# A change to a kernel

A Trainium2 kernel in Tile for eight cores. Each change is traced through the code before it is run; then its result is given, and at the end why.

## The inputs

From the reference program:

~~~python
D_MODEL = 1024
BATCH = 1
SEQ = 1024
DEPTH = 1
N_ATTN_HEADS = 8
ATTN_HEAD_DIM = 64
ATTN_WIDTH = N_ATTN_HEADS * ATTN_HEAD_DIM
N_REC_HEADS = 4
REC_HEAD_DIM = 128
REC_WIDTH = N_REC_HEADS * REC_HEAD_DIM
D_MIX = ATTN_WIDTH + REC_WIDTH
IN_COLS = 3 * ATTN_WIDTH + N_ATTN_HEADS + 4 * REC_WIDTH
SPLIT_POINTS = (ATTN_WIDTH, 2 * ATTN_WIDTH, 3 * ATTN_WIDTH,
                3 * ATTN_WIDTH + N_ATTN_HEADS,
                3 * ATTN_WIDTH + N_ATTN_HEADS + REC_WIDTH,
                3 * ATTN_WIDTH + N_ATTN_HEADS + 2 * REC_WIDTH,
                3 * ATTN_WIDTH + N_ATTN_HEADS + 3 * REC_WIDTH)
D_FF = 2816
CONV_WIDTH = 3
FOX_BLOCK = 128
HGRN_CHUNK = 64
LN_EPS = 1e-5
RMS_EPS = 1e-6
DEEPNORM_ALPHA = (2.0 * DEPTH) ** 0.25
DEEPNORM_BETA = (8.0 * DEPTH) ** -0.25
kernel_name = 'hybrid_fox_hgrn2_deepnorm'
_drawn_inputs = setup_float32
def setup_float32(seed: int = 0) -> dict:
    key = jax.random.key(0)
    ks = jax.random.split(key, 17)
    def nrm(k, shape, scale):
        return jax.random.normal(k, shape, jnp.float32) * scale
    col_scale = jnp.concatenate([
        jnp.ones((2 * ATTN_WIDTH,), jnp.float32),
        jnp.full((ATTN_WIDTH,), DEEPNORM_BETA, jnp.float32),
        jnp.ones((N_ATTN_HEADS + 2 * REC_WIDTH,), jnp.float32),
        jnp.full((REC_WIDTH,), DEEPNORM_BETA, jnp.float32),
        jnp.ones((REC_WIDTH,), jnp.float32)])
    return {
        'x': nrm(ks[0], (BATCH, SEQ, D_MODEL), 1.0),
        'ln_emb_g': 1.0 + nrm(ks[1], (D_MODEL,), 0.05),
        'ln_emb_b': nrm(ks[2], (D_MODEL,), 0.02),
        'w_in': nrm(ks[3], (DEPTH, D_MODEL, IN_COLS), D_MODEL ** -0.5) * col_scale,
        'fox_f_bias': 1.0 + nrm(ks[4], (DEPTH, N_ATTN_HEADS), 0.1),
        'fox_norm_g': 1.0 + nrm(ks[5], (DEPTH, ATTN_WIDTH), 0.05),
        'hgrn_lower_bounds': nrm(ks[6], (DEPTH, REC_WIDTH), 0.1),
        'hgrn_norm_g': 1.0 + nrm(ks[7], (DEPTH, REC_WIDTH), 0.05),
        'w_o': nrm(ks[8], (DEPTH, D_MIX, D_MODEL), D_MIX ** -0.5 * DEEPNORM_BETA),
        'ln_mix_g': 1.0 + nrm(ks[9], (DEPTH, D_MODEL), 0.05),
        'ln_mix_b': nrm(ks[10], (DEPTH, D_MODEL), 0.02),
        'w_up': nrm(ks[11], (DEPTH, D_MODEL, 2 * D_FF), D_MODEL ** -0.5 * DEEPNORM_BETA),
        'conv_w': nrm(ks[12], (DEPTH, CONV_WIDTH, 2 * D_FF), CONV_WIDTH ** -0.5),
        'conv_b': nrm(ks[13], (DEPTH, 2 * D_FF), 0.02),
        'w_down': nrm(ks[14], (DEPTH, D_FF, D_MODEL), D_FF ** -0.5 * DEEPNORM_BETA),
        'ln_ffn_g': 1.0 + nrm(ks[15], (DEPTH, D_MODEL), 0.05),
        'ln_ffn_b': nrm(ks[16], (DEPTH, D_MODEL), 0.02),
    }
def setup_float32(seed=0):
    import zlib
    import numpy as np
    out = dict(_drawn_inputs(seed))
    spreads = {}
    factors = {'fox_f_bias': 3.291,
     'fox_norm_g': 3.367,
     'hgrn_norm_g': 5.851,
     'ln_mix_b': 2.9,
     'conv_b': 8.0,
     'ln_ffn_b': 2.86}
    for name, (base, spread) in spreads.items():
        noise = np.random.default_rng([zlib.crc32(name.encode()), seed]).standard_normal(out[name].shape)
        drawn = base * np.exp(spread * noise) if base else spread * noise
        out[name] = __import__('jax').numpy.asarray(drawn.astype(out[name].dtype))
    for name, factor in factors.items():
        out[name] = (out[name] * factor).astype(out[name].dtype)
    return out
def setup_inputs():
    return {k: jnp.asarray(v).astype(jnp.bfloat16) for k, v in setup_float32(0).items()}
~~~

## The kernel

This version passes the check below.

~~~python
import numpy as np
import ml_dtypes
from concourse import mybir, bass
from concourse.libnrt import PhysicalAddress, get_dma_mask_from_physical, logical_to_physical_core_id, TRN2_NUM_CORES_PER_NODE
from concourse.kernels.custom_comms.operand import DstId, remote_transfer
AF = mybir.ActivationFunctionType
ALU = mybir.AluOpType
AX = mybir.AxisListType
BF = mybir.dt.bfloat16
F32 = mybir.dt.float32
U8 = mybir.dt.uint8
G = [list(range(8))]
NODE = TRN2_NUM_CORES_PER_NODE
ALPHA = 2.0 ** 0.25
NEG = -1e30
def input_shard_spec():
    return {"x": (None, ("core_a", "core_b", "hbm"), None)}
def _tables():
    bf = ml_dtypes.bfloat16
    p = np.arange(128)
    ident = np.eye(128, dtype=np.float32)
    m_qk = np.where(p[None, :] > p[:, None], NEG, 0.0)
    m_kq = np.where(p[None, :] < p[:, None], NEG, 0.0)
    ones = np.ones((128, 128))
    cbf = np.concatenate([ident, m_qk, m_kq, ones, ones / 128.0, ones / 1024.0], axis=1).astype(bf)
    tri = (p[:, None] <= p[None, :]).astype(np.float32)
    cf = np.concatenate([tri, np.ones((128, 128), np.float32)], axis=1)
    s, t = p[:, None], p[None, :]
    lv = []
    for h in (16, 8):
        lv.append((s // (2 * h) == t // (2 * h)) & (s % (2 * h) < h) & (t % (2 * h) >= h))
    lv.append((s // 8 == t // 8) & (s <= t))
    lmask = np.concatenate(lv, axis=1).astype(np.uint8)
    core = np.zeros((8, 128, 4), np.float32)
    vmask = np.zeros((2, 128, 128), np.uint8)
    vfill = np.zeros((2, 128, 128), np.float32)
    for par in range(2):
        vmask[par][:, par * 64:par * 64 + 64] = 1
        vfill[par][:, (1 - par) * 64] = 1.0
    for r in range(8):
        par = r % 2
        core[r, par * 64:par * 64 + 64, 0] = 1.0
        core[r, par * 64:par * 64 + 64, 1] = 0.125
        core[r, (1 - par) * 64, 1] = 1e-3
        core[r, :, 2] = par
        core[r, :, 3] = 1.0 if r else 0.0
    return cbf, cf, lmask, core, vmask, vfill.astype(bf)
def after(tc, inst, target, sync=True):
    cls = mybir.DependencyClass.Sync if sync else mybir.DependencyClass.NoSync
    tc.add_manual_dep(inst.ins, target.ins.name, mybir.DependencyInfo(cls, mybir.DependencyReason.DATA), reason="order")
def kernel(tc, ins, outs):
    nc = tc.nc
    V, S, T, P, D = nc.vector, nc.scalar, nc.tensor, nc.gpsimd, nc.sync
    x = ins["x"]
    w_in = ins["w_in"][0].rearrange("(k p) c -> p k c", p=128)
    out = outs[0]
    pid = nc.partition_id()
    h2 = pid // 2
    par = pid % 2
    cbf_n, cf_n, lm_n, core_n, vm_n, vf_n = _tables()
    t_cbf = nc.inline_tensor(cbf_n, name="t_cbf")
    t_cf = nc.inline_tensor(cf_n, name="t_cf")
    t_lm = nc.inline_tensor(lm_n, name="t_lm")
    t_core = nc.inline_tensor(core_n, name="t_core")
    t_vm = nc.inline_tensor(vm_n, name="t_vm")
    t_vf = nc.inline_tensor(vf_n, name="t_vf")
    with tc.sbuf_pool(name="pers", bufs=1) as pp:
        wup = pp.tile([128, 8, 5632], BF, name="wup")
        wo = pp.tile([128, 8, 1024], BF, name="wo")
        xn = [pp.tile([128, 8, 4, 128], BF, name=f"xn{i}", tag=f"xn{i}") for i in range(2)]
        xr = pp.tile([128, 8, 132], BF, name="xr")
        cb = pp.tile([128, 768], BF, name="cb")
        cvec = pp.tile([128, 34], F32, name="cvec")
        ctap = pp.tile([128, 176], F32, name="ctap")
        ctab = pp.tile([128, 4], F32, name="ctab")
        epst = pp.tile([128, 4], F32, name="epst")
        ident, mqk, mkq = cb[:, 0:128], cb[:, 128:256], cb[:, 256:384]
        ones_b, ones128, ones1024 = cb[:, 384:512], cb[:, 512:640], cb[:, 640:768]
        V.memset(epst[:, 0:1], 1e-5)
        V.memset(epst[:, 1:2], 1e-6)
        V.memset(epst[:, 2:3], 1e-5 / ALPHA ** 2)
        V.memset(epst[:, 3:4], 1.0)
        S.preload_act_table_set("natural_log_exp_and_others")
        with tc.sbuf_pool(name="ph1", bufs=1) as p1:
            xs = p1.tile([128, 1024], BF, name="xs", tag="probs", bufs=3)
            vr = p1.tile([16, 128], BF, name="vr")
            vr2 = p1.tile([18, 128], BF, name="vr2")
            tr0 = p1.tile([88, 128], BF, name="tr0")
            tr1 = p1.tile([88, 128], BF, name="tr1")
            wqk = p1.tile([128, 8, 128], BF, name="wqk")
            wv = p1.tile([128, 8, 72], BF, name="wv")
            wr = p1.tile([128, 4, 8, 128], BF, name="wr")
            fbb = p1.tile([128, 1], BF, name="fbb")
            fb = p1.tile([128, 1], F32, name="fb")
            cf = p1.tile([128, 256], F32, name="cf")
            lmask = p1.tile([128, 3, 128], U8, name="lmask")
            vaug = p1.tile([128, 8, 128], BF, name="vaug")
            for i in range(2):
                D.dma_start(out=xs[:, i * 512:(i + 1) * 512], in_=x[0][:, i * 512:(i + 1) * 512])
            S.dma_start(out=cb[:, 0:128], in_=t_cbf[:, 0:128])
            S.dma_start(out=vr[0:8, :], in_=ins["ln_emb_g"].rearrange("(k p) -> k p", p=128))
            S.dma_start(out=vr[8:16, :], in_=ins["ln_emb_b"].rearrange("(k p) -> k p", p=128))
            for i, base in ((1, 2056), (0, 1544), (3, 3080)):
                D.dma_start(out=wr[:, i], in_=w_in[:, :, bass.ds(h2 * 128 + base, 128)])
            D.dma_start(out=cb[:, 128:768], in_=t_cbf[:, 128:768])
            D.dma_start(out=ctab[:], in_=t_core[bass.ds(pid, 1)].rearrange("o p c -> (o p) c"))
            xT = [p1.tile([128, 4, 128], BF, name=f"xT{i}") for i in range(2)]
            with tc.psum_pool(name="ps0", bufs=1) as ps0:
                pv = ps0.tile([128, 16], BF, name="pv")
                st = p1.tile([128, 2, 6], F32, name="st")
                mv = p1.tile([128, 2], F32, name="mv")
                rs = p1.tile([128, 1], F32, name="rs")
                xh = p1.tile([128, 1024], BF, name="xh", tag="probs", bufs=3)
                for i in range(2):
                    V.bn_stats(st[:, i, :], xs[:, i * 512:(i + 1) * 512])
                V.bn_aggr(mv[:], st[:])
                S.activation(rs[:], mv[:, 1:2], AF.Ln, bias=epst[:, 0:1])
                rsi = S.activation(rs[:], rs[:], AF.Exp, scale=-0.5)
                sgt = S.preload_act_table_set("sigmoid_and_others")
                after(tc, sgt, rsi, sync=False)
                T.transpose(pv[:], vr[:], ident[0:16, 0:16])
                V.tensor_copy(cvec[:, 0:16], pv[:])
                for hh in range(2):
                    V.tensor_scalar(xh[:, hh * 512:(hh + 1) * 512], xs[:, hh * 512:(hh + 1) * 512], mv[:, 0:1], rs[:], ALU.subtract, ALU.mult)
                    pt = ps0.tile([128, 4, 128], BF, name=f"pt{hh}")
                    for k in range(4):
                        T.transpose(pt[:, k, :], xh[:, (hh * 4 + k) * 128:(hh * 4 + k + 1) * 128], ident)
                    for k in range(4):
                        kk_ = hh * 4 + k
                        if k % 2:
                            gate_act = S.activation(xT[hh][:, k, :], pt[:, k, :], AF.Identity, bias=cvec[:, 8 + kk_:9 + kk_], scale=cvec[:, kk_:kk_ + 1])
                        else:
                            gate_mm = V.tensor_scalar(xT[hh][:, k, :], pt[:, k, :], cvec[:, kk_:kk_ + 1], cvec[:, 8 + kk_:9 + kk_], ALU.mult, ALU.add)
                pwarm = ps0.tile([128, 512], F32, name="pwarm")
                for i in range(11):
                    wm = T.matmul(pwarm[:], lhsT=ident, rhs=xh[:, 0:512], start=True, stop=True)
                    after(tc, wm, gate_act)
            P.memset(vaug[:], 0.0)
            P.memset(vaug[:, :, bass.ds(64 - par * 64, 1)], 1.0)
            gfox = p1.tile([128, 1], F32, name="gfox")
            PT = p1.tile([128, 4, 128], BF, name="PT")
            P.memset(PT[:], 0.0)
            qa = p1.tile([128, 1024], BF, name="qa")
            ka = p1.tile([128, 1024], BF, name="ka")
            P.memset(qa[64:96, :], 0.0)
            P.memset(qa[64:67, :], 1.0)
            P.memset(ka[64:96, :], 0.0)
            P.memset(ka[96:97, :], 1.0)
            rmask = p1.tile([128, 4, 128], F32, name="rmask")
            P.memset(rmask[:], 1.0)
            P.memset(rmask[:, :, 0:1], 0.0)
            def lateload(dst, src):
                after(tc, D.dma_start(out=dst, in_=src), gate_mm)
            lateload(wv[:, :, 0:64], w_in[:, :, bass.ds(pid * 64 + 1024, 64)])
            lateload(wv[:, :, 64:72], w_in[:, :, 1536:1544])
            lateload(fbb[:], ins["fox_f_bias"][:, bass.ds(pid, 1)].partition_broadcast(128).rearrange("p a b -> p (a b)"))
            lateload(wqk[:, :, 0:64], w_in[:, :, bass.ds(pid * 64, 64)])
            lateload(wqk[:, :, 64:128], w_in[:, :, bass.ds(pid * 64 + 512, 64)])
            lateload(cf[:], t_cf[:, :])
            lateload(wr[:, 2], w_in[:, :, bass.ds(h2 * 128 + 2568, 128)])
            lateload(vr2[16:17, :], ins["fox_norm_g"][0].rearrange("(k p) -> k p", p=128)[bass.ds(h2, 1), :])
            lateload(vr2[17:18, :], ins["hgrn_norm_g"][0].rearrange("(k p) -> k p", p=128)[bass.ds(h2, 1), :])
            lateload(vr2[0:8, :], ins["ln_mix_g"][0].rearrange("(k p) -> k p", p=128))
            lateload(vr2[8:16, :], ins["ln_mix_b"][0].rearrange("(k p) -> k p", p=128))
            lateload(lmask[:], t_lm[:, :].rearrange("p (l c) -> p l c", l=3))
            lateload(tr0[:], ins["conv_w"][0, 0:2].rearrange("j (t c) -> (j t) c", c=128))
            lateload(tr1[0:44, :], ins["conv_w"][0, 2].rearrange("(t c) -> t c", c=128))
            lateload(tr1[44:88, :], ins["conv_b"][0].rearrange("(t c) -> t c", c=128))
            with tc.collective(replica_groups=G, shared_outs=[xn[0][:], xn[1][:]], sems=2) as cc:
                for i in range(2):
                    cc.remote_dma_broadcast_einops(xn[i][:], xT[i][:], remote_sem=cc.sems[i], repeat="R p k s -> S p R k s")
                for i in range(2):
                    cc.wait_inc(cc.sems[i], 16, acquire=[xn[i][:]])
            Lf = p1.tile([128, 512], F32, name="Lf")
            vrec = p1.tile([128, 4, 128], BF, name="vrec")
            silq = p1.tile([128, 512], BF, name="silq")
            kk = p1.tile([128, 512], BF, name="kk")
            gate = p1.tile([128, 512], BF, name="gate")
            lf = p1.tile([128, 8], F32, name="lf")
            zf = p1.tile([128, 8], F32, name="zf")
            fsend = p1.tile([128, 8, 132], BF, name="fsend")
            rsend = p1.tile([128, 8, 68], BF, name="rsend")
            rrecv = pp.tile([128, 8, 68], BF, name="rrecv")
            frecv = pp.tile([128, 8, 132], BF, name="frecv")
            with tc.psum_pool(name="psA", bufs=1, reuse_waits="tile") as psA:
                BUFS = {"h": 2, "s1": 2, "s2": 2, "pO": 1, "sm": 1}
                def bank(tag, shape=(128, 512), dt=F32):
                    return psA.tile(list(shape), dt, name="bk_" + tag, tag=tag, bufs=BUFS[tag])
                def half_rows(k):
                    return xn[k // 4][:, bass.ds(par * 4, 4), k % 4, :]
                pr = [bank("h"), bank("h"), bank("s1")]
                pq = [bank("s1"), bank("s2")]
                for kh_ in range(2):
                    for i, wi in enumerate((1, 0, 3)):
                        for k in range(kh_ * 4, kh_ * 4 + 4):
                            T.matmul(pr[i][:].rearrange("p (r s) -> p r s", r=4), lhsT=wr[:, wi, k, :], rhs=half_rows(k), start=k == 0, stop=k == 7)
                e_f = p1.tile([128, 512], F32, name="e_f", tag="e_", bufs=2)
                S.activation(e_f[:], pr[0][:], AF.Exp, scale=-1.0)
                V.tensor_scalar(e_f[:], e_f[:], 4.85e8, None, ALU.min)
                S.activation(Lf[:], e_f[:], AF.Ln, bias=1.0)
                bp = p1.tile([128, 4, 128], F32, name="bp")
                bpf = bp[:].rearrange("p c t -> p (c t)")
                V.tensor_tensor_scan(bpf, rmask[:].rearrange("p c t -> p (c t)"), Lf[:], 0.0, ALU.mult, ALU.add)
                s_f = p1.tile([128, 512], F32, name="s_f", tag="e_", bufs=2)
                S.activation(s_f[:], Lf[:], AF.Exp, scale=-1.0)
                V.tensor_tensor(kk[:], e_f[:], s_f[:], ALU.mult)
                e_q = p1.tile([128, 512], F32, name="e_q", tag="g_", bufs=2)
                S.activation(e_q[:], pr[1][:], AF.Exp, scale=-1.0)
                P.tensor_scalar(e_q[:], e_q[:], 1e18, None, ALU.min)
                S.activation(e_q[:], e_q[:], AF.Ln, bias=1.0)
                S.activation(e_q[:], e_q[:], AF.Exp, scale=-1.0)
                V.tensor_tensor(silq[:], pr[1][:], e_q[:], ALU.mult)
                e_g = p1.tile([128, 512], F32, name="e_g", tag="g_", bufs=2)
                S.activation(e_g[:], pr[2][:], AF.Exp, scale=-1.0)
                P.tensor_scalar(e_g[:], e_g[:], 1e18, None, ALU.min)
                S.activation(e_g[:], e_g[:], AF.Ln, bias=1.0)
                S.activation(e_g[:], e_g[:], AF.Exp, scale=-1.0)
                V.tensor_tensor(gate[:], pr[2][:], e_g[:], ALU.mult)
                V.tensor_copy(fb[:], fbb[:])
                for b in range(2):
                    pv = bank("pO" if b else "sm", (128, 4, 72))
                    for i in range(4):
                        t = b * 4 + i
                        for k in range(8):
                            T.matmul(pv[:, i, :], lhsT=xn[k // 4][:, t, k % 4, :], rhs=wv[:, k, :], start=k == 0, stop=k == 7)
                    V.tensor_scalar(zf[:, b * 4:b * 4 + 4], pv[:, :, bass.ds(pid + 64, 1)].rearrange("p t o -> p (t o)"), fb[:, 0:1], None, ALU.add)
                    V.tensor_copy(vaug[:, b * 4:b * 4 + 4, bass.ds(par * 64, 64)], pv[:, :, 0:64])
                az = p1.tile([128, 8], F32, name="az")
                V.scalar_tensor_tensor(az[:], zf[:], -1.0, zf[:], ALU.mult, ALU.min)
                ei = S.activation(az[:], az[:], AF.Exp)
                S.activation(az[:], az[:], AF.Ln, bias=1.0)
                V.scalar_tensor_tensor(lf[:], zf[:], 0.0, az[:], ALU.min, ALU.subtract)
                lpre = p1.tile([128, 8], F32, name="lpre")
                V.memset(lpre[:, 0:1], 0.0)
                V.tensor_tensor_scan(lpre[:, 1:8], rmask[:, 0, 1:8], lf[:, 0:7], 0.0, ALU.mult, ALU.add)
                pcs = bank("sm", (128, 8))
                T.matmul(pcs[:], lhsT=cf[:, 0:128], rhs=lf[:], start=True, stop=False)
                T.matmul(pcs[:], lhsT=cf[:, 128:256], rhs=lpre[:], start=False, stop=True)
                c3 = p1.tile([128, 8, 3], BF, name="c3")
                cr = p1.tile([128, 8], F32, name="cr")
                V.tensor_scalar(c3[:, :, 0], pcs[:], -1.0, None, ALU.mult)
                V.scalar_tensor_tensor(cr[:], pcs[:], -1.0, c3[:, :, 0], ALU.mult, ALU.subtract)
                V.tensor_copy(c3[:, :, 1], cr[:])
                V.tensor_tensor(c3[:, :, 2], cr[:], c3[:, :, 1], ALU.subtract)
                for b in range(2):
                    pcr = bank("s2")
                    for t in range(4):
                        T.matmul(pcr[0:3, t * 128:(t + 1) * 128], lhsT=c3[:, b * 4 + t, :], rhs=ident, start=True, stop=True)
                    S.copy(ka[64:67, b * 512:(b + 1) * 512], pcr[0:3, :])
                for n in range(2):
                    for k in range(8):
                        T.matmul(pq[n][:].rearrange("p (r s) -> p r s", r=4), lhsT=wqk[:, k, :], rhs=xn[k // 4][:, n * 4:n * 4 + 4, k % 4, :], start=k == 0, stop=k == 7)
                for n in range(2):
                    S.activation(qa[0:64, n * 512:(n + 1) * 512], pq[n][0:64, :], AF.Copy, scale=0.125)
                    S.copy(ka[0:64, n * 512:(n + 1) * 512], pq[n][64:128, :])
                pvr = bank("s2", (128, 4, 128))
                for st_ in range(4):
                    for k in range(8):
                        T.matmul(pvr[:, st_, :], lhsT=xn[k // 4][:, bass.ds(par * 4 + st_, 1), k % 4, :].rearrange("p o s -> p (o s)"), rhs=wr[:, 2, k, :], start=k == 0, stop=k == 7)
                S.copy(vrec[:], pvr[:])
                wu = ins["w_up"][0].rearrange("(k p) c -> p k c", p=128)
                wor = ins["w_o"][0].rearrange("(k p) c -> p k c", p=128)
                stream = []
                def load(dst, src, gate_inst):
                    d = D.dma_start(out=dst, in_=src)
                    if gate_inst is not None:
                        after(tc, d, gate_inst)
                    if len(stream) >= 3:
                        after(tc, d, stream[-3])
                    stream.append(d)
                def load_up(g, gate_inst):
                    for half in range(2):
                        c0 = half * 2816 + g * 256
                        load(wup[:, :, c0:c0 + 256], wu[:, :, c0:c0 + 256], gate_inst)
                for i in range(4):
                    load(wo[:, 2 * i:2 * i + 2, :], wor[:, 2 * i:2 * i + 2, :], gate_mm)
                for g in range(6):
                    load_up(g, gate_mm)
                eb = p1.tile([128, 4, 128], F32, name="eb")
                S.activation(eb[:], bp[:], AF.Exp, scale=-1.0)
                qh = p1.tile([128, 4, 128], BF, name="qh")
                q4 = silq[:].rearrange("p (c t) -> p c t", c=4)
                k4 = kk[:].rearrange("p (c t) -> p c t", c=4)
                kh = p1.tile([128, 4, 128], BF, name="kh")
                d0 = p1.tile([128, 512], F32, name="D", tag="D", bufs=3)
                e0 = p1.tile([128, 512], BF, name="E", tag="E", bufs=3)
                P.tensor_tensor(d0[:].rearrange("p (c t) -> p c t", c=4), bp[:], bp[:, :, 127:128].to_broadcast([128, 4, 128]), ALU.subtract)
                S.activation(e0[:], d0[:], AF.Exp)
                V.tensor_tensor(kh[:], k4, e0[:].rearrange("p (c t) -> p c t", c=4), ALU.mult)
                pkt = bank("h", (128, 4, 128), BF)
                for c in range(4):
                    T.transpose(pkt[:, c, :], kh[:, c, :], ident)
                khT = p1.tile([128, 4, 128], BF, name="khT")
                S.copy(khT[:], pkt[:])
                pU = bank("h", (128, 4, 128))
                for c in range(4):
                    T.matmul(pU[:, c, :], lhsT=khT[:, c, :], rhs=vrec[:, c, :], start=True, stop=True)
                Sf = p1.tile([128, 3, 128], F32, name="Sf")
                Sb = p1.tile([128, 4, 128], BF, name="Sb")
                V.tensor_copy(Sf[:, 0, :], pU[:, 0, :])
                for c in range(1, 4):
                    V.scalar_tensor_tensor(Sf[:, c, :] if c < 3 else Sb[:, 3, :], Sf[:, c - 1, :], eb[:, c, 127:128], pU[:, c, :], ALU.mult, ALU.add)
                P.tensor_copy(Sb[:, 0:3, :], Sf[:])
                P.tensor_tensor(qh[:], q4, eb[:], ALU.mult)
                ep = p1.tile([128, 4], F32, name="ep")
                V.memset(ep[:, 0:1], 1.0)
                for c in range(1, 4):
                    V.tensor_tensor(ep[:, c:c + 1], ep[:, c - 1:c], eb[:, c - 1, 127:128], ALU.mult)
                qf = p1.tile([128, 4, 128], BF, name="qf")
                P.tensor_tensor(qf[:], qh[:], ep[:].unsqueeze(2).to_broadcast([128, 4, 128]), ALU.mult)
                Sall = p1.tile([128, 8, 128], BF, name="Sall")
                Sx = p1.tile([128, 128], BF, name="Sx")
                with tc.collective(replica_groups=G, shared_outs=[Sall[:]], sems=1) as cc:
                    cc.remote_dma_broadcast_einops(Sall[:], Sb[:, 3, :], remote_sem=cc.sems[0], repeat="R p f -> S p R f")
                    cc.wait_inc(cc.sems[0], 16, acquire=[Sall[:]])
                pw = bank("sm", (128, 18), BF)
                T.transpose(pw[:], vr2[:], ident[0:18, 0:18])
                V.tensor_copy(cvec[:, 16:34], pw[:])
                pc = bank("sm", (128, 176), BF)
                T.transpose(pc[:, 0:88], tr0[:], ident[0:88, 0:88])
                T.transpose(pc[:, 88:176], tr1[:], ident[0:88, 0:88])
                V.tensor_copy(ctap[:], pc[:])
                tapv = ctap[:].rearrange("p (j t) -> p j t", j=4)
                V.tensor_scalar(tapv[:, :, 22:44], tapv[:, :, 22:44], 1.0 / ALPHA, None, ALU.mult)
                V.tensor_tensor(gfox[:], cvec[:, 32:33], ctab[:, 0:1], ALU.mult)
                h2p = (pid + 7) // 2
                for sgm in range(2):
                    for hh in range(2):
                        P.tensor_scalar(xr[:, hh * 4:hh * 4 + 4, sgm * 66 + 2:sgm * 66 + 66],
                                        xn[hh][:, bass.ds(h2 + 4 * sgm, 1), :, bass.ds(par * 64, 64)].rearrange("p o k s -> p (o k) s"), ALPHA, None, ALU.mult)
                        hr = h2p if sgm else (h2p + 4) % 8
                        P.tensor_scalar(xr[:, hh * 4:hh * 4 + 4, sgm * 66:sgm * 66 + 2],
                                        xn[hh][:, bass.ds(hr, 1), :, bass.ds(126 - par * 64, 2)].rearrange("p o k s -> p (o k) s"), ALPHA, None, ALU.mult)
                def level(li):
                    h = (64, 32, 16, 8)[li]
                    nb = 512 // (2 * h)
                    Dd = p1.tile([128, 512], F32, name="D", tag="D", bufs=3)
                    Ee = p1.tile([128, 512], BF, name="E", tag="E", bufs=3)
                    dv = Dd[:].rearrange("p (b t) -> p b t", b=nb)
                    ev = Ee[:].rearrange("p (b t) -> p b t", b=nb)
                    bv = bpf.rearrange("p (b t) -> p b t", b=nb)
                    eng = P
                    eng.tensor_tensor(dv, bv, bv[:, :, h - 1:h].to_broadcast([128, nb, 2 * h]), ALU.subtract)
                    S.activation(ev[:, :, 0:h], dv[:, :, 0:h], AF.Exp)
                    S.activation(ev[:, :, h:2 * h], dv[:, :, h:2 * h], AF.Exp, scale=-1.0)
                    M = p1.tile([128, 512], BF, name="M", tag="M", bufs=3)
                    mvw = M[:].rearrange("p (b t) -> p b t", b=nb)
                    V.tensor_tensor(mvw[:, :, 0:h], ev[:, :, 0:h], kk[:].rearrange("p (b t) -> p b t", b=nb)[:, :, 0:h], ALU.mult)
                    V.tensor_tensor(mvw[:, :, h:2 * h], ev[:, :, h:2 * h], silq[:].rearrange("p (b t) -> p b t", b=nb)[:, :, h:2 * h], ALU.mult)
                    pl = bank("h", (128, 4, 128))
                    for c in range(4):
                        T.matmul(pl[:, c, :], lhsT=M[:, c * 128:(c + 1) * 128], rhs=M[:, c * 128:(c + 1) * 128], start=True, stop=True)
                    if h == 64:
                        S.copy(PT[0:64, :, 64:128], pl[0:64, :, 64:128])
                    elif h == 32:
                        S.copy(PT[0:32, :, 32:64], pl[0:32, :, 32:64])
                        S.copy(PT[64:96, :, 96:128], pl[64:96, :, 96:128])
                    else:
                        V.copy_predicated(PT[:], lmask[:, li - 2, :].unsqueeze(1).to_broadcast([128, 4, 128]), pl[:])
                def diag8():
                    b8 = bpf.rearrange("p (b t) -> p b t", b=64)
                    Dd = p1.tile([128, 512], F32, name="D", tag="D", bufs=3)
                    Eq = p1.tile([128, 512], BF, name="E", tag="E", bufs=3)
                    Ek = p1.tile([128, 512], BF, name="E", tag="E", bufs=3)
                    Qd = p1.tile([128, 512], BF, name="Qd", tag="M", bufs=3)
                    Kd = p1.tile([128, 512], BF, name="Kd", tag="M", bufs=3)
                    P.tensor_tensor(Dd[:].rearrange("p (b t) -> p b t", b=64), b8, b8[:, :, 3:4].to_broadcast([128, 64, 8]), ALU.subtract)
                    S.activation(Eq[:], Dd[:], AF.Exp, scale=-1.0)
                    S.activation(Ek[:], Dd[:], AF.Exp)
                    V.tensor_tensor(Qd[:], Eq[:], silq[:], ALU.mult)
                    V.tensor_tensor(Kd[:], Ek[:], kk[:], ALU.mult)
                    pl = bank("h", (128, 4, 128))
                    for c in range(4):
                        T.matmul(pl[:, c, :], lhsT=Kd[:, c * 128:(c + 1) * 128], rhs=Qd[:, c * 128:(c + 1) * 128], start=True, stop=True)
                    V.copy_predicated(PT[:], lmask[:, 2, :].unsqueeze(1).to_broadcast([128, 4, 128]), pl[:])
                mx = p1.tile([128, 8, 2], F32, name="mx")
                mb = p1.tile([128, 8], BF, name="mb")
                def fox_max(i):
                    w = (i + 1) * 128
                    nch = 1 if w <= 512 else 2
                    for c in range(nch):
                        n0, n1 = c * 512, min(w, c * 512 + 512)
                        pS = bank("s1")
                        dg = n1 == w
                        T.matmul(pS[:, 0:n1 - n0], lhsT=qa[0:96, i * 128:w], rhs=ka[0:96, n0:n1], start=True, stop=not dg)
                        if dg:
                            T.matmul(pS[:, i * 128 - n0:w - n0], lhsT=ident, rhs=mqk, start=False, stop=True)
                        V.tensor_reduce(mx[:, i, c:c + 1], pS[:, 0:n1 - n0], AX.X, ALU.max)
                    V.tensor_reduce(mb[:, i:i + 1], mx[:, i, 0:nch], AX.X, ALU.max, negate=True)
                    pm = bank("sm", (128, 128))
                    T.matmul(pm[0:1, :], lhsT=mb[:, i:i + 1], rhs=ident, start=True, stop=True)
                    S.copy(qa[96:97, i * 128:w], pm[0:1, :])
                pO = {}
                def fox_out(i):
                    pr_ = p1.tile([128, 8, 128], BF, name="probs", tag="probs", bufs=3)
                    qsl = slice(i * 128, (i + 1) * 128)
                    for c in range(0, i + 1, 4):
                        pS = bank("s2", (128, 4, 128))
                        js = range(c, min(c + 4, i + 1))
                        for j in js:
                            lastj = j == js[-1]
                            if j == i:
                                T.matmul(pS[:, j - c, :], lhsT=ident, rhs=mkq, start=j == c, stop=False, skip_group_check=True)
                            T.matmul(pS[:, j - c, :], lhsT=ka[0:97, j * 128:(j + 1) * 128], rhs=qa[0:97, qsl], start=j == c and j != i, stop=lastj, skip_group_check=True)
                        S.activation(pr_[:, c:js[-1] + 1, :], pS[:, 0:len(js), :], AF.Exp)
                    if i % 4 == 0:
                        pO[i // 4] = bank("pO")
                    for j in range(i + 1):
                        T.matmul(pO[i // 4][:, (i % 4) * 128:(i % 4) * 128 + 128], lhsT=vaug[:, j, :], rhs=pr_[:, j, :], start=i % 4 == 0 and j == 0, stop=i % 4 == 3 and j == i, skip_group_check=True)
                def fox_norm(n):
                    sqf = p1.tile([128, 512], BF, name="sqf", bufs=1)
                    rf = p1.tile([128, 512], F32, name="rf", tag="g_", bufs=2)
                    S.activation(sqf[:], pO[n][:], AF.Square, scale=ctab[:, 1:2])
                    pss = bank("s2")
                    T.matmul(pss[:], lhsT=ones_b, rhs=sqf[:], start=True, stop=True)
                    og = p1.tile([128, 512], BF, name="og", tag="og", bufs=1)
                    rfb = p1.tile([128, 512], BF, name="rfb", tag="rfb", bufs=1)
                    S.activation(og[:], pO[n][:], AF.Copy, scale=gfox[:, 0:1])
                    S.activation(rf[:], pss[:], AF.Ln)
                    S.activation(rfb[:], rf[:], AF.Exp, scale=-0.5)
                    V.tensor_tensor(fsend[:, :, n * 66 + 2:n * 66 + 66], og[:].rearrange("p (s r) -> p s r", s=8),
                                    rfb[:].rearrange("p (s r) -> p s r", s=8), ALU.mult)
                def rec_out():
                    po = bank("h", (128, 4, 128))
                    for c in range(4):
                        T.matmul(po[:, c, :], lhsT=vrec[:, c, :], rhs=PT[:, c, :], start=c == 0, stop=False, skip_group_check=True)
                        if c:
                            T.matmul(po[:, c, :], lhsT=Sb[:, c - 1, :], rhs=qh[:, c, :], start=False, stop=False, skip_group_check=True)
                    V.tensor_scalar(Sx[:], Sall[:, bass.ds(h2 * 2, 1), :].rearrange("p o f -> p (o f)"), ctab[:, 2:3], None, ALU.mult)
                    pof = po[:].rearrange("p c t -> p (c t)")
                    T.matmul(pof, lhsT=Sx[:], rhs=qf[:].rearrange("p c t -> p (c t)"), start=False, stop=True, skip_group_check=True)
                    sq = p1.tile([128, 512], BF, name="sq")
                    S.activation(sq[:], pof, AF.Square)
                    pss = bank("h")
                    T.matmul(pss[:], lhsT=ones128, rhs=sq[:], start=True, stop=True)
                    rr = p1.tile([128, 512], F32, name="rr", tag="e_", bufs=2)
                    rrb = p1.tile([128, 512], BF, name="rrb")
                    S.activation(rr[:], pss[:], AF.Ln, bias=epst[:, 1:2])
                    S.activation(rrb[:], rr[:], AF.Exp, scale=-0.5)
                    V.scalar_tensor_tensor(rrb[:], gate[:], cvec[:, 33:34], rrb[:], ALU.mult, ALU.mult)
                    V.tensor_tensor(rsend[:, :, 2:66], pof.rearrange("p (s r) -> p s r", s=8), rrb[:].rearrange("p (s r) -> p s r", s=8), ALU.mult)
                    V.tensor_copy(rsend[:, 1:8, 0:2], rsend[:, 0:7, 64:66])
                    V.tensor_copy(rsend[:, 0, 66:68], rsend[:, 7, 64:66])
                P.memset(rsend[:, 0, 0:2], 0.0)
                P.memset(rsend[:, 1:8, 66:68], 0.0)
                P.memset(fsend[:, 0, 0:2], 0.0)
                level(0)
                level(1)
                fox_max(0)
                fox_max(1)
                level(2)
                fox_out(0)
                fox_max(2)
                level(3)
                fox_out(1)
                fox_max(3)
                diag8()
                fox_out(2)
                fox_max(4)
                rec_out()
                fox_out(3)
                fox_norm(0)
                for i in range(5, 8):
                    fox_max(i)
                    fox_out(i - 1)
                fox_out(7)
                fox_norm(1)
                V.tensor_copy(fsend[:, 1:8, 0:2], fsend[:, 0:7, 64:66])
                V.tensor_copy(fsend[:, 0, 66:68], fsend[:, 7, 64:66])
                V.tensor_copy(fsend[:, 1:8, 66:68], fsend[:, 0:7, 130:132])
            with tc.collective(replica_groups=G, shared_outs=[rrecv[:], frecv[:]], sems=2) as cc:
                cc.remote_dma_broadcast_einops(rrecv[:], rsend[:], remote_sem=cc.sems[0], rearrange="R p S f -> S p R f")
                cc.wait_inc(cc.sems[0], 16, acquire=[rrecv[:]])
                cc.remote_dma_broadcast_einops(frecv[:], fsend[:], remote_sem=cc.sems[1], rearrange="R p S f -> S p R f")
                cc.wait_inc(cc.sems[1], 16, acquire=[frecv[:]])
        with tc.sbuf_pool(name="ph2", bufs=1, reuse_waits="tile") as p2:
            wd = p2.tile([128, 22, 1024], BF, name="wd")
            gb = p2.tile([128, 2, 1024], BF, name="gb")
            x1T = p2.tile([128, 8, 132], BF, name="x1T")
            with tc.psum_pool(name="psE", bufs=1) as psE:
                fp = p2.tile([128, 4, 132], BF, name="fp")
                r2 = rrecv[:].rearrange("p (h o) f -> p h o f", o=2)
                f2 = frecv[:].rearrange("p (h o) f -> p h o f", o=2)
                V.tensor_tensor(r2[:, :, 1, 0:2], r2[:, :, 1, 0:2], r2[:, :, 0, 66:68], ALU.add)
                V.tensor_tensor(fp[:], f2[:, :, 0, :], f2[:, :, 1, :], ALU.add)
                z = p2.tile([128, 8, 132], BF, name="z")
                z2 = p2.tile([128, 8, 132], BF, name="z2")
                pst = psE.tile([128, 2, 132], F32, name="pst")
                pz = [psE.tile([128, 3, 132], F32, name=f"pz{b}") for b in range(3)]
                for m in range(8):
                    for j in range(4):
                        T.matmul(pz[m // 3][:, m % 3, :], lhsT=wo[:, 4 + j, m * 128:(m + 1) * 128], rhs=r2[:, j, :, 0:66], start=m % 3 == 0 and j == 0, stop=False, skip_group_check=True)
                gate2 = None
                for b in range(3):
                    nm = 3 if b < 2 else 2
                    m0 = b * 3
                    for i in range(nm):
                        for j in range(4):
                            mm = T.matmul(pz[b][:, i, :], lhsT=wo[:, j, (m0 + i) * 128:(m0 + i + 1) * 128], rhs=fp[:, j, :], start=False, stop=i == nm - 1 and j == 3, skip_group_check=True)
                            gate2 = gate2 or mm
                    V.tensor_tensor(z[:, m0:m0 + nm, :], pz[b][:, 0:nm, :], xr[:, m0:m0 + nm, :], ALU.add)
                    S.activation(z2[:, m0:m0 + nm, :], z[:, m0:m0 + nm, :], AF.Square)
                for g in range(6, 11):
                    load_up(g, gate2)
                wdr = ins["w_down"][0].rearrange("(k p) c -> p k c", p=128)
                for i in range(0, 22, 2):
                    load(wd[:, i:i + 2, :], wdr[:, i:i + 2, :], gate2)
                load(gb[:, 0, :], ins["ln_ffn_g"][0].partition_broadcast(128), gate2)
                load(gb[:, 1, :], ins["ln_ffn_b"][0].partition_broadcast(128), gate2)
                for m in range(8):
                    T.matmul(pst[:, 0, :], lhsT=ones1024, rhs=z[:, m, :], start=m == 0, stop=False, skip_group_check=True)
                for m in range(8):
                    T.matmul(pst[:, 1, :], lhsT=ones1024, rhs=z2[:, m, :], start=False, stop=m == 7, skip_group_check=True)
                mub = p2.tile([128, 132], BF, name="mub")
                musq = p2.tile([128, 132], F32, name="musq")
                var = p2.tile([128, 132], F32, name="var")
                rsb = p2.tile([128, 132], BF, name="rsb")
                S.activation(musq[:], pst[:, 0, :], AF.Square)
                V.tensor_copy(mub[:], pst[:, 0, :])
                V.tensor_tensor(var[:], pst[:, 1, :], musq[:], ALU.subtract)
                V.tensor_scalar(var[:], var[:], 0.0, None, ALU.max)
                S.activation(var[:], var[:], AF.Ln, bias=epst[:, 0:1])
                rsi = S.activation(rsb[:], var[:], AF.Exp, scale=-0.5)
                gel = S.preload_act_table_set("gelu_and_others")
                after(tc, gel, rsi, sync=False)
                V.tensor_tensor(z[:], z[:], mub[:].unsqueeze(1).to_broadcast([128, 8, 132]), ALU.subtract)
                for hh in range(2):
                    V.tensor_tensor(z[:, hh * 4:hh * 4 + 4, :], z[:, hh * 4:hh * 4 + 4, :], rsb[:].unsqueeze(1).to_broadcast([128, 4, 132]), ALU.mult)
                    for m in range(hh * 4, hh * 4 + 4):
                        if m % 4 == 3:
                            S.activation(x1T[:, m, :], z[:, m, :], AF.Identity, bias=cvec[:, 24 + m:25 + m], scale=cvec[:, 16 + m:17 + m])
                        else:
                            V.tensor_scalar(x1T[:, m, :], z[:, m, :], cvec[:, 16 + m:17 + m], cvec[:, 24 + m:25 + m], ALU.mult, ALU.add)
                V.tensor_scalar(x1T[:, :, 0:2], x1T[:, :, 0:2], ctab[:, 3:4], None, ALU.mult)
            x1o = p2.tile([128, 8, 128], BF, name="x1o")
            for a in range(2):
                P.tensor_copy(x1o[:, :, a * 64:a * 64 + 64], x1T[:, :, a * 66 + 2:a * 66 + 66])
            ob = p2.tile([128, 1024], BF, name="ob")
            g4 = [pp.tile([128, 2, 8, 256], BF, name=f"g4{i}", tag=f"xn{i}") for i in range(2)]
            for i in range(2):
                P.memset(g4[i][:].rearrange("p a b c -> p (a b c)").bitcast(mybir.dt.uint32), 0)
            with tc.psum_pool(name="psF", bufs=1) as psF:
                pout = psF.tile([128, 2, 512], F32, name="pout")
                hT = p2.tile([128, 22, 128], BF, name="hT")
                def up(g):
                    pu = psF.tile([128, 2, 2, 66], F32, name="pu", bufs=6)
                    for half in range(2):
                        c0 = half * 2816 + g * 128
                        for k in range(8):
                            T.matmul(pu[:, half].rearrange("p a b -> p (a b)"), lhsT=wup[:, k, c0:c0 + 128], rhs=x1T[:, k, :], start=k == 0, stop=k == 7)
                    cv = p2.tile([128, 2, 2, 64], F32, name="cv", bufs=3)
                    ga = p2.tile([128, 2, 64], F32, name="ga", bufs=3)
                    for half in range(2):
                        t = half * 22 + g
                        S.activation(cv[:, half], pu[:, half, :, 2:66], AF.Identity, bias=tapv[:, 3, t:t + 1], scale=tapv[:, 2, t:t + 1])
                        V.scalar_tensor_tensor(cv[:, half], pu[:, half, :, 1:65], tapv[:, 1, t:t + 1], cv[:, half], ALU.mult, ALU.add)
                        V.scalar_tensor_tensor(cv[:, half], pu[:, half, :, 0:64], tapv[:, 0, t:t + 1], cv[:, half], ALU.mult, ALU.add)
                        if half == 0:
                            gi = S.activation(ga[:], cv[:, 0], AF.Gelu)
                            after(tc, gi, gel, sync=False)
                    V.tensor_tensor(hT[:, g, :].rearrange("p (a b) -> p a b", a=2), ga[:], cv[:, 1], ALU.mult)
                    return gi
                def down(g):
                    for n in range(2):
                        T.matmul(pout[:, n, :], lhsT=hT[:, g, :], rhs=wd[:, g, n * 512:(n + 1) * 512], start=False, stop=g == 21, skip_group_check=True)
                up(0)
                up(1)
                for m in range(8):
                    T.matmul(pout[:, m // 4, (m % 4) * 128:(m % 4) * 128 + 128], lhsT=x1o[:, m, :], rhs=ident,
                             start=m % 4 == 0, stop=False, skip_group_check=True)
                for g in range(2, 22):
                    gi = up(g)
                    down(g - 2)
                lnt2 = S.preload_act_table_set("natural_log_exp_and_others")
                after(tc, lnt2, gi, sync=False)
                down(20)
                down(21)
                st2 = p2.tile([128, 2, 6], F32, name="st2")
                mv2 = p2.tile([128, 2], F32, name="mv2")
                rs2 = p2.tile([128, 2], F32, name="rs2")
                xh2 = p2.tile([128, 1024], BF, name="xh2")
                for i in range(2):
                    V.bn_stats(st2[:, i, :], pout[:, i, :])
                V.bn_aggr(mv2[:], st2[:])
                S.activation(rs2[:, 0:1], mv2[:, 1:2], AF.Ln, bias=epst[:, 2:3])
                S.activation(rs2[:, 0:1], rs2[:, 0:1], AF.Exp, scale=-0.5)
                V.scalar_tensor_tensor(rs2[:, 1:2], mv2[:, 0:1], -1.0, rs2[:, 0:1], ALU.mult, ALU.mult)
                ov = out[0].rearrange("(g s p) f -> g p s f", g=2, s=8, p=64)
                for c in range(4):
                    sl = slice(c * 256, (c + 1) * 256)
                    src = pout[:, c // 2, (c % 2) * 256:(c % 2) * 256 + 256]
                    if c % 2:
                        V.tensor_scalar(xh2[:, sl], src, rs2[:, 0:1], rs2[:, 1:2], ALU.mult, ALU.add)
                    else:
                        S.activation(xh2[:, sl], src, AF.Identity, bias=rs2[:, 1:2], scale=rs2[:, 0:1])
                    V.tensor_tensor(xh2[:, sl], xh2[:, sl], gb[:, 0, sl], ALU.mult)
                    V.tensor_tensor(ob[:, sl], xh2[:, sl], gb[:, 1, sl], ALU.add)
                with tc.collective(replica_groups=G, shared_outs=[g4[0][:], g4[1][:]], sems=4) as cc:
                    for arm in tc.SwitchCoreId([mybir.EngineType.Pool], n=4 * NODE):
                        base = arm.logical - arm.logical % 8
                        me = arm.logical % 8
                        p0 = logical_to_physical_core_id(base, arm.node_id_4)
                        m = get_dma_mask_from_physical(arm.pa.phys, p0)
                        for i in range(4):
                            cc.remote_dma_fused([remote_transfer(dst_ids=[DstId(rid=arm.pa.rid, pnc=PhysicalAddress.from_phys(p0).pnc)], dma_engine_mask=m,
                                                                 remote_sem=cc.sems[i].sem, src=ob[:, i * 256:(i + 1) * 256], dst=g4[i // 2][:, i % 2, me, :])])
                        if me == 0:
                            for i in range(4):
                                cc.wait_inc(cc.sems[i], 4 * 16 + 4 * 8, acquire=[g4[i // 2][:, i % 2]])
                for i in range(4):
                    sl = slice(i * 256, (i + 1) * 256)
                    D.dma_start(out=ov[0][:, :, sl], in_=g4[i // 2][0:64, i % 2])
                    S.dma_start(out=ov[1][:, :, sl], in_=g4[i // 2][64:128, i % 2])
~~~

## The check

Each version is built for the chip and then run in the instruction-level simulator with its race detector on. The run must end, and the outputs must be finite and agree with the reference within bounds. A version can fail by a data race, a semaphore race, a deadlock, NaN or inf, wrong values, a read of memory that it has not written, or a refusal by the build. The simulator fills memory that was never written with NaN and refuses most reads of bytes that still belong to an earlier tile. Tile gives a tile its slot at its first write; tiles of one tag take their slots in the order in which the code first writes them, while other ready work may be reordered; a deadlock over slots is found when the kernel is built.

## Change 1, to the kernel above

~~~diff
--- before.py
+++ after.py
@@ -116,8 +116,6 @@
                 V.bn_aggr(mv[:], st[:])
                 S.activation(rs[:], mv[:, 1:2], AF.Ln, bias=epst[:, 0:1])
                 rsi = S.activation(rs[:], rs[:], AF.Exp, scale=-0.5)
-                sgt = S.preload_act_table_set("sigmoid_and_others")
-                after(tc, sgt, rsi, sync=False)
                 T.transpose(pv[:], vr[:], ident[0:16, 0:16])
                 V.tensor_copy(cvec[:, 0:16], pv[:])
                 for hh in range(2):
@@ -537,8 +535,6 @@
                 P.tensor_copy(x1o[:, :, a * 64:a * 64 + 64], x1T[:, :, a * 66 + 2:a * 66 + 66])
             ob = p2.tile([128, 1024], BF, name="ob")
             g4 = [pp.tile([128, 2, 8, 256], BF, name=f"g4{i}", tag=f"xn{i}") for i in range(2)]
-            for i in range(2):
-                P.memset(g4[i][:].rearrange("p a b c -> p (a b c)").bitcast(mybir.dt.uint32), 0)
             with tc.psum_pool(name="psF", bufs=1) as psF:
                 pout = psF.tile([128, 2, 512], F32, name="pout")
                 hT = p2.tile([128, 22, 128], BF, name="hT")
~~~

### Trace

1. Hunk 1 drops `sgt = S.preload_act_table_set("sigmoid_and_others")` and its `after(tc, sgt, rsi, sync=False)`: a ScalarE table load and one order edge; no buffer, bank or semaphore. Hunk 2 drops two `P.memset` calls that zero all of `g4[0]` and `g4[1]`, tiles `[128, 2, 8, 256]` BF in pool `pers`, tags `xn0` and `xn1`, one slot each.

2. Hunk 1, names. `sgt` is used only in the removed `after`. `rsi` is assigned by the Exp line, which stays, and is assigned again in `psE` before `after(tc, gel, rsi, sync=False)`. No dangling name remains.

3. Hunk 1, tables. Could an ACTIVATE run with the wrong set? After `rsi`, ScalarE runs `AF.Identity` into `xT[hh][:, k, :]` for k = 1, 3, then Exp on `pr[0]`, Ln, Copy and Square. The earlier `S.preload_act_table_set("natural_log_exp_and_others")` stays, and that set holds exp and ln. The Trainium skill, under "ScalarE: Activation LUTs", says cheap functions such as identity and copy are in every set, and that a back-end pass puts a load before any activation needing one. The removed load changes time only. Its edge was NoSync and named only the load, so no data order goes with it. Closed.

4. Hunk 2, size and slot. `xn[i]` holds 8*4*128*2 = 8192 bytes per partition; `g4[i]` holds 2*8*256*2 = 8192. With `bufs=1` per tag (pool default), `g4[0]` takes exactly the bytes of `xn[0]`. Sizes are unchanged, so no space question arises.

5. Hunk 2, first write. With the memset the first write of `g4[i]` was local to every core. Now the only writers are the remote transfers with `dst=g4[i // 2][:, i % 2, me, :]`, inside `tc.collective(... shared_outs=[g4[0][:], g4[1][:]], sems=4)`. Does a tile without a local write get a slot? `Sall`, `rrecv` and `frecv` are also first written by a collective as `shared_outs`, so building it that way is an accepted form. The release of `xn` against incoming writes depends on the collective's entry handshake, whose code is not printed; no verdict is rested on it.

6. Hunk 2, who receives. Each arm computes `base = arm.logical - arm.logical % 8`, and `p0` from `base`. For logical core 0: base 0, me 0, destination core 0, column block `me` = 0. For core 3: base 0, me 3, destination still core 0, block 3. For core 7: destination core 0, block 7. For i = 0..3, `g4[0][:,0]`, `g4[0][:,1]`, `g4[1][:,0]`, `g4[1][:,1]` of core 0 each get blocks 0..7, 256 columns wide. So on core 0 every byte is written: 2*8*256 elements over 128 partitions, the memset is redundant there.

7. Core 0's reads. `if me == 0:` waits `cc.wait_inc(cc.sems[i], 4 * 16 + 4 * 8, acquire=[...])`, four sems at 96 each, as before. The counts did not depend on the memset. The DMAs to `ov` on core 0 follow the acquire. Closed for core 0.

8. Cores 1 to 7. Which lines write their `g4`? No transfer names them as destination, and the wait is skipped in their arms. Yet the last loop is outside `SwitchCoreId` and the collective, with no core condition: `D.dma_start(out=ov[0][:, :, sl], in_=g4[i // 2][0:64, i % 2])` and `S.dma_start(out=ov[1][:, :, sl], in_=g4[i // 2][64:128, i % 2])`. On core 3 at i = 0 the DMA reads `g4[0][0:64, 0]`, all 8 blocks; at i = 3, `g4[1]`'s second half. Before the change those bytes were zeros from `P.memset`. Now nothing has written them under the name `g4`.

9. What do those bytes hold? The slot of tag `xn0` on core 3 last received `xn[0]` from the first collective, and was read by projections, `xr` and so on. So the bytes are finite data of an earlier tile, not fresh NaN. The simulator refuses most reads of bytes still belonging to an earlier tile. Could the declaration in `shared_outs` count as a write on every core? It declares a target; the bytes on core 3 receive no store, and the removed memset covered exactly that gap. The read is thus met on seven of eight cores, on any schedule.

10. Weighing. Hunk 1 costs nothing in correctness. Hunk 2 leaves cores 1 to 7 copying out a `g4` that no instruction wrote, over old `xn` bytes. If the refusal did not occur, stale values would go to those cores' outputs, with effect dependent on unseen output gathering. The certain fault is the read of another tile's data, so the forecast is a failed run at the final output DMAs on a core other than 0.

Verdict before the run: it reads memory that it has not written, or goes out of bounds (chance of passing: 8 in 100).

### Result

The version read memory that it had not written, or went out of bounds.

~~~text
concourse.bass_interp.WorkerFailure: Worker process crashed during simulation: 7 (exit code 1), 8 (exit code 1)
Worker 7 raised RuntimeError: Attempt to read data for sbuf tensor g40_1002 (id: 122) accessed memory that's potentially conflicting with
- xn0_106 (line 70, id: 8)
(The other workers' errors are in this exception's `raised`, and on stderr.)
~~~

## Why change 1 failed

Another version passed the same check. Against the failing version:

~~~diff
--- before.py
+++ after.py
@@ -532,9 +532,11 @@
                 V.tensor_scalar(x1T[:, :, 0:2], x1T[:, :, 0:2], ctab[:, 3:4], None, ALU.mult)
             x1o = p2.tile([128, 8, 128], BF, name="x1o")
             for a in range(2):
-                P.tensor_copy(x1o[:, :, a * 64:a * 64 + 64], x1T[:, :, a * 66 + 2:a * 66 + 66])
+                xoi = P.tensor_copy(x1o[:, :, a * 64:a * 64 + 64], x1T[:, :, a * 66 + 2:a * 66 + 66])
             ob = p2.tile([128, 1024], BF, name="ob")
             g4 = [pp.tile([128, 2, 8, 256], BF, name=f"g4{i}", tag=f"xn{i}") for i in range(2)]
+            for i in range(2):
+                after(tc, P.memset(g4[i][:].rearrange("p a b c -> p (a b c)").bitcast(mybir.dt.uint32), 0), xoi, sync=False)
             with tc.psum_pool(name="psF", bufs=1) as psF:
                 pout = psF.tile([128, 2, 512], F32, name="pout")
                 hT = p2.tile([128, 22, 128], BF, name="hT")
~~~

The removed `P.memset(g4[i]...)` was the only write that every core made to its own `g4`. `g4[0]` has `tag=f"xn{i}"` in a pool with `bufs=1`, and both tiles take 8192 bytes per partition, so it occupies the bytes of `xn[0]`.

Afterwards the only writers are the fused transfers. Their destination is always `p0`, the core at `base`; for cores 1 to 7 no transfer names their `g4`.

Yet the last loop is unconditional: every core runs `D.dma_start(out=ov[0]..., in_=g4[i // 2][0:64, i % 2])` and its `S` twin. The message says that a read of `g40_1002` met bytes of `xn0_106`. Those output DMAs are the only readers of `g4`, so one of them made the refused read. The rule, from the section on the check and the message: most reads of bytes still belonging to an earlier tile are refused, and this one was.

The DMAs also stand in the passing kernel, where the memset protected them. The repair's `P.memset` restores that write, which cures it: cores 1 to 7 send zeros and core 0's zeros are overwritten. Its `xoi` edge is order only.

On a chip those cores would copy old `xn` values out. Whether that harms depends on how the cores' outputs are combined, which is not printed; not run.

The trace in hindsight. Step 8 decided it: no transfer targets cores 1 to 7, while the closing DMAs carry no core condition. Step 9 named the shared `xn0` slot, which the message confirms.

Two wordings are wrong about waiting. Step 7's "`if me == 0:` waits `cc.wait_inc(cc.sems[i]`" is false: the call only announces 4 * 16 + 4 * 8 = 96, and the later DMAs wait. Step 8's "the wait is skipped in their arms" suggests those cores' DMAs go unheld; the join pads the other arms up to 96.

Step 9's "seven of eight cores" follows from the code, but the message prints only workers 7 and 8. Step 5 rested nothing on the unprinted handshake. How outputs are gathered (step 10) stays open.

To carry over. When a memset of a remote-write destination is removed, list which cores the transfers actually target, and check that no other core reads its own copy afterwards, above all when the tile reuses an earlier tile's slot.
